# Rescheduling of the second half's transposed-input loads, the w2 preparation and the last-phase evacuation and output stages

A Trainium2 kernel in Tile, reviewed for correctness before it was run.

## The reference

~~~python
import jax, jax.numpy as jnp
from jax import lax
import numpy as np
D_MODEL = 1024
BATCH = 1
SEQ = 2048
DEPTH = 1
CHUNK = 64
D_MIX = D_MODEL
D_A = D_MIX // 2
D_B = D_MIX - D_A
A_HEADS = 4
A_BLOCK = 128
A_HEAD_DIM = D_A // A_HEADS
B_HEADS = 4
B_DK = D_B // 2
B_DV = D_B
B_HEAD_K = B_DK // B_HEADS
B_HEAD_V = B_DV // B_HEADS
B_GATE_RANK = 16
B_GATE_TAU = 16.0
D_FF = 4 * D_MODEL
D_IN = 2 * D_A + 2 * B_DK + 2 * B_DV + B_GATE_RANK
EPS = 1e-6
kernel_name = "hybrid_gmlp_gla_sqrelu_sandwich"
def rmsnorm(x, g):
    xf = x.astype(jnp.float32)
    xf = xf * lax.rsqrt(jnp.mean(xf * xf, axis=-1, keepdims=True) + EPS)
    return (xf * g.astype(jnp.float32)).astype(x.dtype)
def layernorm(x, g, b):
    xf = x.astype(jnp.float32)
    mu = jnp.mean(xf, axis=-1, keepdims=True)
    xc = xf - mu
    xf = xc * lax.rsqrt(jnp.mean(xc * xc, axis=-1, keepdims=True) + EPS)
    return (xf * g.astype(jnp.float32) + b.astype(jnp.float32)).astype(x.dtype)
def gmlp_mixer(zu, zv, ln_g, ln_b, ws, bs, out_g):
    bsz, s, _ = zu.shape
    u = jax.nn.gelu(zu)
    v = layernorm(jax.nn.gelu(zv), ln_g, ln_b)
    n_blk = s // A_BLOCK
    v = v.reshape(bsz, n_blk, A_BLOCK, A_HEADS, A_HEAD_DIM)
    pos = jnp.arange(A_BLOCK) // CHUNK
    mask = pos[:, None] >= pos[None, :]
    w = jnp.where(mask[None], ws, jnp.zeros_like(ws))
    mixed = jnp.einsum('hij,bnjhc->bnihc', w, v) + jnp.transpose(bs)[None, None, :, :, None]
    out = u * mixed.reshape(bsz, s, D_A)
    return rmsnorm(out, out_g)
def gla_mixer(zq, zk, zv, zg, zlr, gate_w, gate_b, out_g):
    dt = zq.dtype
    bsz, s, _ = zq.shape
    n_c = s // CHUNK
    f32 = jnp.float32
    q = zq.astype(f32) * (B_HEAD_K ** -0.5)
    k = zk.astype(f32)
    v = zv.astype(f32)
    log_a = jax.nn.log_sigmoid(zlr.astype(f32) @ gate_w.astype(f32) + gate_b.astype(f32)) / B_GATE_TAU
    def to_chunks(t, d):
        return jnp.transpose(t.reshape(bsz, n_c, CHUNK, B_HEADS, d), (0, 3, 1, 2, 4))
    q, k, log_a = to_chunks(q, B_HEAD_K), to_chunks(k, B_HEAD_K), to_chunks(log_a, B_HEAD_K)
    v = to_chunks(v, B_HEAD_V)
    cum = jnp.cumsum(log_a, axis=-2)
    last = cum[..., -1:, :]
    qe = q * jnp.exp(cum)
    ke = k * jnp.exp(-cum)
    kd = k * jnp.exp(last - cum)
    tril = jnp.tril(jnp.ones((CHUNK, CHUNK), dtype=bool))
    scores = jnp.einsum('bhnid,bhnjd->bhnij', qe, ke)
    scores = jnp.where(tril, scores, 0.0)
    o_intra = jnp.einsum('bhnij,bhnjv->bhniv', scores, v)
    upd = jnp.einsum('bhnjd,bhnjv->bhndv', kd, v)
    dec = jnp.exp(last[..., 0, :])
    def step(state, inp):
        d_c, u_c = inp
        return d_c[..., None] * state + u_c, state
    s0 = jnp.zeros((bsz, B_HEADS, B_HEAD_K, B_HEAD_V), f32)
    _, s_prev = lax.scan(step, s0, (jnp.moveaxis(dec, 2, 0), jnp.moveaxis(upd, 2, 0)))
    s_prev = jnp.moveaxis(s_prev, 0, 2)
    o_inter = jnp.einsum('bhnid,bhndv->bhniv', qe, s_prev)
    o = jnp.transpose(o_intra + o_inter, (0, 2, 3, 1, 4))
    o = o.reshape(bsz, s, B_HEADS, B_HEAD_V)
    o = rmsnorm(o, out_g.reshape(B_HEADS, B_HEAD_V)).reshape(bsz, s, B_DV)
    return (o * jax.nn.silu(zg.astype(f32))).astype(dt)
def setup_inputs(seed: int = 0) -> dict:
    key = jax.random.key(seed)
    ks = jax.random.split(key, 20)
    n = jax.random.normal
    def gain(k, d):
        return 1.0 + 0.05 * n(k, (DEPTH, d), jnp.float32)
    return {
        "x": n(ks[0], (BATCH, SEQ, D_MODEL), jnp.float32),
        "pre_mix_g": gain(ks[1], D_MODEL),
        "w_in": n(ks[2], (DEPTH, D_MODEL, D_IN), jnp.float32) * D_MODEL ** -0.5,
        "gmlp_ln_g": gain(ks[3], D_A),
        "gmlp_ln_b": 0.02 * n(ks[4], (DEPTH, D_A), jnp.float32),
        "gmlp_ws": n(ks[5], (DEPTH, A_HEADS, A_BLOCK, A_BLOCK), jnp.float32) * A_BLOCK ** -0.5,
        "gmlp_bs": 1.0 + 0.1 * n(ks[6], (DEPTH, A_HEADS, A_BLOCK), jnp.float32),
        "gmlp_out_g": gain(ks[7], D_A),
        "gla_gate_w": n(ks[8], (DEPTH, B_GATE_RANK, B_DK), jnp.float32) * B_GATE_RANK ** -0.5,
        "gla_gate_b": 0.5 * n(ks[9], (DEPTH, B_DK), jnp.float32),
        "gla_out_g": gain(ks[10], B_DV),
        "w_out": n(ks[11], (DEPTH, D_MIX, D_MODEL), jnp.float32) * D_MIX ** -0.5,
        "post_mix_g": gain(ks[12], D_MODEL),
        "pre_ff_g": gain(ks[13], D_MODEL),
        "w_ff1": n(ks[14], (DEPTH, D_MODEL, D_FF), jnp.float32) * D_MODEL ** -0.5,
        "w_ff2": n(ks[15], (DEPTH, D_FF, D_MODEL), jnp.float32) * D_FF ** -0.5,
        "post_ff_g": gain(ks[16], D_MODEL),
    }
def reference(x, pre_mix_g, w_in, gmlp_ln_g, gmlp_ln_b, gmlp_ws, gmlp_bs, gmlp_out_g,
              gla_gate_w, gla_gate_b, gla_out_g, w_out, post_mix_g, pre_ff_g,
              w_ff1, w_ff2, post_ff_g):
    cuts = [D_A, 2 * D_A, 2 * D_A + B_DK, 2 * D_A + 2 * B_DK,
            2 * D_A + 2 * B_DK + B_DV, 2 * D_A + 2 * B_DK + 2 * B_DV]
    h = x
    for l in range(DEPTH):
        y = rmsnorm(h, pre_mix_g[l])
        z = y @ w_in[l]
        zu, zv, zq, zk, zvb, zg, zlr = jnp.split(z, cuts, axis=-1)
        a = gmlp_mixer(zu, zv, gmlp_ln_g[l], gmlp_ln_b[l], gmlp_ws[l], gmlp_bs[l], gmlp_out_g[l])
        b = gla_mixer(zq, zk, zvb, zg, zlr, gla_gate_w[l], gla_gate_b[l], gla_out_g[l])
        m = jnp.concatenate([a, b], axis=-1) @ w_out[l]
        h = h + rmsnorm(m, post_mix_g[l])
        f = rmsnorm(h, pre_ff_g[l]) @ w_ff1[l]
        f = jnp.square(jax.nn.relu(f)) @ w_ff2[l]
        h = h + rmsnorm(f, post_ff_g[l])
    return h
_drawn_inputs = setup_inputs
def setup_inputs(seed=0):
    import zlib
    import numpy as np
    out = dict(_drawn_inputs(seed))
    spreads = {}
    factors = {'gmlp_ln_g': 10.357,
     'gmlp_ln_b': 25.083,
     'gla_out_g': 2.869,
     'gmlp_bs': 3.854,
     'gmlp_out_g': 2.971}
    for name, (base, spread) in spreads.items():
        noise = np.random.default_rng([zlib.crc32(name.encode()), seed]).standard_normal(out[name].shape)
        drawn = base * np.exp(spread * noise) if base else spread * noise
        out[name] = __import__('jax').numpy.asarray(drawn.astype(out[name].dtype))
    for name, factor in factors.items():
        out[name] = (out[name] * factor).astype(out[name].dtype)
    return out
~~~

## The kernel before

This version passed the check below.

Parts that the change does not touch are left out, as marked.

~~~python
from contextlib import ExitStack
import numpy as np
import concourse.bass as bass
import concourse.tile as tile
from concourse import mybir
from concourse._compat import with_exitstack
F32 = mybir.dt.float32
F32R = mybir.dt.float32r
U32 = mybir.dt.uint32
AF = mybir.ActivationFunctionType
ALU = mybir.AluOpType
PSUM = bass.MemoryType.PSUM
DRAM = bass.MemoryType.DRAM
P = 128
D = 1024
S = 2048
KT = D // P
DFF = 4 * D
EPS = 1e-6
TB = 512
NB = S // TB
TPB = TB // P
NT = S // P
NBIG = 36
NW = 6
NS = 5
NQ = 16
RP = 1024
NP = S // RP
H = RP // 2
NPAIR = H // P
NC = NQ // 2
NSP = 36
WINO = {"p1": ("a11", "b11", "A"), "p2": ("a12", "b21", "B"), "p3": ("s4", "b22", "C"), "p4": ("a22", "t4", "A"),
        "p5": ("s1", "t1", "C"), "p6": ("s2", "t2", "A"), "p7": ("s3", "t3", "A")}
FIRST = ("p1", "p2", "p6", "p5", "p7", "p4", "p3")
RIGHT = [WINO[n][1] for n in FIRST]
SECOND = ("p1", "p6", "p5", "p7", "p4", "p3", "p2")
GROUPS = {
# ... lines 40 to 46 left out
class Jobs:
    def __init__(self):
        self.queue = []
        self.active = []
        self.now = 0
    def add(self, *jobs):
        self.queue.extend(jobs)
    def step(self):
# ... lines 55 to 61 left out
        for x in self.active:
            if x[2] <= self.now:
                wait = next(x[1], None)
                if wait is None:
                    self.active.remove(x)
                else:
# ... lines 68 to 82 left out
):
# ... lines 84 to 86 left out
    cst = ctx.enter_context(tc.tile_pool(name="cst", bufs=1))
    dram = ctx.enter_context(tc.tile_pool(name="dram", bufs=1, space=DRAM))
    ps = ctx.enter_context(tc.tile_pool(name="ps", bufs=4, space=PSUM))
    wp = ctx.enter_context(tc.tile_pool(name="wp", bufs=1, reuse_waits="tile"))
    wqp = ctx.enter_context(ExitStack())
    wq = wqp.enter_context(tc.tile_pool(name="wq", bufs=1, side="right", reuse_waits="tile"))
    frp = ctx.enter_context(ExitStack())
    bigp = ctx.enter_context(ExitStack())
    big = bigp.enter_context(tc.tile_pool(name="big", bufs=1, reuse_waits="tile"))
    mixp = ctx.enter_context(ExitStack())
    mix = mixp.enter_context(tc.tile_pool(name="mix", bufs=1, side="right", reuse_waits="tile"))
    h_d = [dram.tile([P, D], F32, name=f"h_d{i}") for i in range(NT)]
    ht_d = [dram.tile([P, KT, TB], F32, name=f"ht_d{b}") for b in range(NB)]
    f_d = [[dram.tile([P, 2, D], F32, name=f"f_d{p}_{q}") for q in range(NQ)] for p in range(NP)]
    b_d = [[dram.tile([P, 4, H], F32, name=f"b_d{p}_{k}") for k in range(4)] for p in range(NP)]
    t_d = [{key: dram.tile([P, 2, 2, 512], F32, name=f"t_d{c}_{key}") for key in RIGHT} for c in range(NC)]
    mhalf = cst.tile([P, 4], F32, name="mhalf")
    v.memset(mhalf, -0.5)
    gpre = cst.tile([P, KT], F32, name="gpre")
    dma.dma_start(gpre, pre_mix_g)
    ident = cst.tile([P, P], F32, name="ident")
    outg = cst.tile([P, KT], F32, name="outg")
    fgt = cst.tile([P, KT], F32, name="fgt")
    def slot(name, dt=F32, tag="big"):
        return big.tile([P, 512], dt, name=name, tag=tag, bufs=4 if tag == "four" else NBIG)
    def split_lo(out_lo, src, hi):
        v.tensor_tensor(out_lo, src, hi.bitcast(F32), ALU.subtract)
    def mm3(ps, ahi, alo, bhi, blo, start, stop, **kw):
# ... lines 115 to 117 left out
    def bank(name, tag="mx"):
        return ps.tile([P, 512], F32, name=name, tag=tag)
    def rsqrt(small, ss, n, scale, name):
        r = small.tile([P, n], F32, name=f"rs_{name}", tag="rs", bufs=9)
# ... lines 122 to 124 left out
    lng = mix.tile([P, 512], F32, name="lng")
    lnb = mix.tile([P, 512], F32, name="lnb")
    gw = mix.tile([16, 256], F32, name="gw")
    gb = mix.tile([P, 256], F32, name="gb")
    wt = mix.tile([P, 512], F32, name="wt")
    bs = mix.tile([P, 4], F32, name="bs")
    msk = mix.tile([P, P], U32, name="msk")
    trif = mix.tile([P, 260], F32, name="trif")
    trir = mix.tile([P, 260], F32R, name="trir")
    stm = [mix.tile([P, 512], F32, name=f"stm{i}") for i in range(2)]
    qtm = [mix.tile([P, 512], F32, name=f"qtm{i}") for i in range(2)]
    pg = wp.tile([P, D], F32, name="pg", tag="pg")
# ... lines 137 to 154 left out
    def stage(name):
        return wp.tile([P, 512], F32, name=name, tag="ws", bufs=NS)
# ... lines 157 to 164 left out
    def load_w(name, src, cols, k, gain=None):
# ... lines 166 to 171 left out
        hi = wq.tile([P, 512], F32R, name=f"wh_{name}_{k}", tag="wh", bufs=NW)
        lo = wq.tile([P, 512], F32R, name=f"wl_{name}_{k}", tag="wl", bufs=NW)
# ... lines 174 to 180 left out
        return hi, lo
    def product(name, ks, lhs, rhs, evac, steps=1, before=None):
        pss = None
        for k in ks:
# ... lines 185 to 196 left out
    def stats_x(b):
        ss = mix.tile([P, 2, TPB], F32, name=f"ssx{b}", tag="ssx", bufs=2)
# ... lines 199 to 208 left out
        r = mix.tile([P, TPB], F32, name=f"rx{b}", tag="rx", bufs=2)
# ... lines 210 to 217 left out
    state = None
    def put(i, src, part):
        pt = bank(f"pt{i}_{part}")
        for k in range(4):
# ... lines 222 to 238 left out
    def gla(i):
# ... lines 240 to 243 left out
        lrt = mix.tile([16, P], F32, name=f"lrt{i}", tag="lrt", bufs=2)
# ... lines 245 to 248 left out
        xs = mix.tile([P, 256], F32, name=f"xs{i}", tag="xs", bufs=2)
        v.tensor_tensor(xs, p1[:, 0:256], gb, ALU.add)
        e = mix.tile([P, 256], F32, name=f"e{i}", tag="e", bufs=2)
# ... lines 252 to 255 left out
        lah = mix.tile([P, 256], F32R, name=f"lah{i}", tag="lah", bufs=2)
        lal = mix.tile([P, 256], F32R, name=f"lal{i}", tag="lal", bufs=2)
# ... lines 258 to 269 left out
        e1 = mix.tile([P, 256], F32, name=f"e1_{i}", tag="e1", bufs=1)
        e2 = mix.tile([P, 256], F32, name=f"e2_{i}", tag="e2", bufs=1)
        e3 = mix.tile([P, 256], F32, name=f"e3_{i}", tag="e3", bufs=1)
        dec = mix.tile([P, 4], F32, name=f"dec{i}", tag="dec", bufs=3)
# ... lines 274 to 277 left out
        qe = mix.tile([P, 256], F32, name=f"qe{i}", tag="qe", bufs=2)
        ke = mix.tile([P, 256], F32, name=f"ke{i}", tag="ke", bufs=2)
        kd = mix.tile([P, 256], F32, name=f"kd{i}", tag="kd", bufs=2)
# ... lines 281 to 288 left out
        kt = mix.tile([P, 256], F32, name=f"kt{i}", tag="kt", bufs=2)
# ... lines 290 to 306 left out
        if before is not None:
            sp = mix.tile([P, 256], F32, name=f"sp{i}", tag="sp", bufs=2)
# ... lines 309 to 311 left out
        if i < NT - 1:
# ... lines 313 to 317 left out
            state = mix.tile([P, 256], F32, name=f"st{i}", tag="st", bufs=2)
# ... lines 319 to 332 left out
        ss = mix.tile([P, 4], F32, name=f"sso{i}", tag="sso", bufs=2)
# ... lines 334 to 342 left out
    def jk(i, h):
        return mix.tile([P, P], F32, name=f"jo{i}_{h}", tag="jo", bufs=1)
    def spatial(i):
        vv = z["v", i]
        st = mix.tile([P, 6], F32, name=f"bn{i}", tag="bn", bufs=2)
        v.bn_stats(st, vv)
        mv = mix.tile([P, 2], F32, name=f"mv{i}", tag="mv", bufs=2)
# ... lines 350 to 363 left out
    def gate(i):
        u, vv = z.pop(("u", i)), z.pop(("v", i))
        v.tensor_tensor(u, u, vv, ALU.mult)
        ss = mix.tile([P, 1], F32, name=f"ssa{i}", tag="ssa", bufs=2)
# ... lines 368 to 372 left out
    def finish(b, part):
        while b >= 0 and any((i, part) not in ab for i in range(b * TPB, (b + 1) * TPB)):
            if not jobs.step():
                jobs.now += 1
    mm_out = {}
    sums_h = {}
    def out_evac(b, hf):
        def go(t, pst):
            i = b * TPB + t
            if hf == 0:
                h = wp.tile([P, D], F32, name=f"h{i}", tag="h", bufs=4)
                if t == 0:
                    sums_h[b] = wp.tile([P, 3, TPB], F32, name=f"ssm{b}", tag="ssm", bufs=2)
                mm_out[i] = (h, sums_h[b][:, :, t:t + 1])
            h, ss = mm_out[i]
            cs = slice(hf * 512, (hf + 1) * 512)
            a.activation(h[:, cs], pst, AF.Square, accum_out=ss[:, hf, :])
            v.tensor_tensor(h[:, cs], pst, pg[:, cs], ALU.mult)
        return go
    def hpost(i):
        b, t = i // TPB, i % TPB
        h, ss = mm_out.pop(i)
        xr = wp.tile([P, D], F32, name=f"xq{i}", tag="xr", bufs=4)
        with tc.issue_after(loads[f"{min(b + 1, NB - 1)}_k"]):
            dma.dma_start(xr, x[i * P:(i + 1) * P, :])
        v.tensor_tensor(ss[:, 0, :], ss[:, 0, :], ss[:, 1, :], ALU.add)
        r = rsqrt(wp, ss[:, 0, :], 1, 1.0 / D, f"m{i}")
        v.scalar_tensor_tensor(h, h, r, xr, ALU.mult, ALU.add)
        dma.dma_start(h_d[i], h)
        a.activation(xr, h, AF.Square, accum_out=ss[:, 2, :])
        r = rsqrt(wp, ss[:, 2, :], 1, 1.0 / D, f"h{i}")
        a.activation(xr, h, AF.Copy, scale=r)
        yield 3
        for hf in range(2):
# ... lines 407 to 410 left out
    def turn(i, xr, hf):
# ... lines 412 to 416 left out
        hs = wp.tile([P, 512], F32, name=f"hts{i}_{hf}", tag="hts", bufs=2)
        v.tensor_tensor(
            hs.rearrange("p (k t) -> p k t", k=4), pt.rearrange("p (k t) -> p k t", k=4),
            fgt[:, hf * 4:hf * 4 + 4].unsqueeze(2).broadcast_to([P, 4, P]), ALU.mult,
        )
        dma.dma_start(ht_d[b][:, hf * 4:hf * 4 + 4, t * P:(t + 1) * P],
                      hs.rearrange("p (k t) -> p k t", k=4))
    def row(t):
        return slice(t * P, (t + 1) * P)
    def plus(eng, out_, x_, y_):
        eng.tensor_tensor(out_, x_, y_, ALU.add)
    def minus(eng, out_, x_, y_):
        eng.tensor_tensor(out_, x_, y_, ALU.subtract)
    def sums(p, k):
        bs_ = []
        for c in range(2):
            st = wp.tile([P, D], F32, name=f"hs{p}_{k}_{c}", tag="xr", bufs=4)
            for n in range(2):
                dma.dma_start(st[:, n * H:(n + 1) * H], ht_d[2 * p + n][:, k + 4 * c, :])
            bs_.append((st[:, 0:H], st[:, H:RP]))
        (b11, b12), (b21, b22) = bs_
        t1, t2 = (wp.tile([P, 512], F32, name=f"ht{n}_{p}_{k}", tag="hts", bufs=2) for n in (1, 2))
        yield 1
        minus(v, t1, b12, b11)
        minus(v, t2, b22, t1)
        minus(v, b12, b22, b12)
        minus(v, b21, b21, t2)
        for n, t in enumerate((t1, t2, b12, b21)):
            dma.dma_start(b_d[p][k][:, n, :], t)
    ht = {}
    PAIRS = [(key, k) for key in RIGHT for k in range(4)]
    def read_ht(p, n, st):
        key, k = PAIRS[n]
        if key[0] == "t":
            dma.dma_start(st, b_d[p][k][:, int(key[1]) - 1, :])
        else:
            dma.dma_start(st, ht_d[2 * p + int(key[2]) - 1][:, k + 4 * (int(key[1]) - 1), :])
    def split_ht(p, n, st):
        key, k = PAIRS[n]
        pair = []
        for part in "hl":
            if 10 <= n < 20:
                pair.append(fr.tile([P, H], F32R, name=f"h{part}{p}_{key}_{k}", tag="ht", bufs=20))
            else:
                pair.append(slot(f"h{part}{p}_{key}_{k}", F32R))
        hi, lo = ht[p, key, k] = pair
        a.copy(hi, st)
        split_lo(lo, st, hi)
    def out_proj(b, steps=2, also=None):
        def before(hf, k):
# ... lines 467 to 479 left out
    def y(b):
        def part(k, t):
            if (b, k) not in ys:
                ys[b, k] = load_y(b, k)
            return tuple(z_[:, row(t)] for z_ in ys[b, k])
        return part
    def keep(b, key, func):
        def go(t, pst):
            i = b * TPB + t
            if key in "qk":
                zt = mix.tile([P, pst.shape[-1]], F32, name=f"z{key}_{i}", tag=f"z{key}", bufs=4)
            else:
                zt = slot(f"z{key}_{i}", tag="four" if key == "g" else "big")
            if func is None:
                v.tensor_scalar(zt, pst, rx[b][:, t:t + 1], None, ALU.mult)
            else:
                lookup(zt, pst, func, scale=rx[b][:, t:t + 1])
            z[key, i] = zt
        return go
    def group(b, g, func, before=None):
        product(f"{b}_{g}", range(KT), y(b), lambda k: load_w(f"{b}_{g}", w_in, GROUPS[g], k),
                keep(b, g, func), 2, before)
    for b in range(NB):
# ... lines 503 to 510 left out
        if b == NB - 1:
            jobs.add(*((lambda k=k: sums(0, k), 1) for k in range(4)))
        group(b, "vb", AF.Copy)
        if b == 0:
# ... lines 515 to 518 left out
        if b > 0:
            group(b, "g", AF.Silu, lambda k: finish(b - 1, 1) if k == KT - 1 else None)
        jobs.add(*((lambda i=i: gla(i), 2) for i in tiles))
        if b > 0:
            out_proj(b - 1)
            jobs.add(*((lambda i=i - TPB: hpost(i), 3) for i in tiles))
        group(b, "v", AF.Gelu_apprx_tanh)
        jobs.add(*((lambda i=i: spatial(i), 4) for i in tiles))
        if b < NB - 1:
            stats = stats_x(b + 1)
# ... lines 529 to 533 left out
            ys[b + 1, KT - 1] = load_y(b + 1, KT - 1)
        else:
            group(b, "u", AF.Gelu_apprx_tanh)
        finish(b, 3)
        jobs.add(*((lambda i=i: gate(i), 4) for i in tiles))
    fr = None
    begun_ht = []
    def ahead(hf, k):
        nonlocal fr
        if hf == 0 and k == 1:
            mixp.close()
            fr = frp.enter_context(tc.tile_pool(name="fr", bufs=1, side="right", reuse_waits="tile"))
        for _ in range(2 if hf or k == 3 else int(1 <= k < 3)):
            if len(begun_ht) < 20:
                n = len(begun_ht)
                st = slot(f"hr0_{n}", tag="four")
                read_ht(0, n, st)
                split_ht(0, n, st)
                begun_ht.append(n)
    out_proj(NB - 1, 4, ahead)
    ENG = mybir.EngineType
    first = ctx.enter_context(ExitStack())
    first.enter_context(tc.manual_schedule(engines={ENG.DVE, ENG.Activation, ENG.Pool, ENG.SP}))
    steps = [(p, q) for p in range(NP) for q in range(NQ)]
    NST = len(steps)
    seq = [(0, "p1")]
    for s in range(NST):
        seq += [(s, n) for n in FIRST[1:5]] + ([(s + 1, "p1")] if s + 1 < NST else []) + [(s, "p4"), (s, "p3")]
    at = {sn: i for i, sn in enumerate(seq)}
    todo = {}
    def plan(tick, fn, *args):
        todo.setdefault(tick, []).append((fn, args))
    def do(tick):
        for fn, args in todo.pop(tick, ()):
            fn(*args)
    wsrc, lhs = {}, {}
    def read_w1(s, n):
        p, q = steps[s]
        st = wp.tile([P, D], F32, name=f"w1s{s}_{n}", tag="xr", bufs=4)
        dma.dma_start(st, w1[2 * q + n])
        part = wsrc.setdefault(s, {})
        part[f"a{n + 1}1"], part[f"a{n + 1}2"] = st[:, 0:512], st[:, 512:D]
    def sum_w1(s, name):
        part = wsrc[s]
        if name == "s1":
            part[name] = stage(f"s1_{s}")
            plus(v, part[name], part["a21"], part["a22"])
        elif name == "s2":
            part[name] = stage(f"s2_{s}")
            minus(v, part[name], part["s1"], part["a11"])
        elif name == "s3":
            part[name] = part["a21"]
            minus(v, part[name], part["a11"], part["a21"])
        else:
            part[name] = part["s2"]
            minus(v, part[name], part["a12"], part["s2"])
    def split_w1(s, name):
        src = wsrc[s][name]
        hi = wq.tile([P, 512], F32R, name=f"wh_{s}_{name}", tag="wh", bufs=NW)
        lo = wq.tile([P, 512], F32R, name=f"wl_{s}_{name}", tag="wl", bufs=NW)
        a.copy(hi, src)
        split_lo(lo, src, hi)
        lhs[s, name] = hi, lo
    for s in range(NST):
        base = 7 * s + 1
        for n in FIRST:
            plan(at[s, n] - 4, split_w1, s, WINO[n][0])
        for name, t in (("s1", -6), ("s2", -5), ("s3", -3), ("s4", -2)):
            todo.setdefault(base + t, []).insert(0, (sum_w1, (s, name)))
        if s >= 2:
            plan(base - 14 - 1, read_w1, s, 0)
            plan(base - 14 + 2, read_w1, s, 1)
    last_h = {}
    sh = sums_h[NB - 1]
    def read_x(t):
        i = NT - TPB + t
        xr = fr.tile([P, D], F32, name=f"xq{i}", tag="w2s", bufs=3)
        dma.dma_start(xr, x[i * P:(i + 1) * P, :])
        last_h[t] = mm_out.pop(i)[0], xr
    def norm_m():
        v.tensor_tensor(sh[:, 0, :], sh[:, 0, :], sh[:, 1, :], ALU.add)
        last_h["r"] = rsqrt(wp, sh[:, 0, :], TPB, 1.0 / D, "m_last")
    def residual(t):
        h, xr = last_h[t]
        v.scalar_tensor_tensor(h, h, last_h["r"][:, t:t + 1], xr, ALU.mult, ALU.add)
        dma.dma_start(h_d[NT - TPB + t], h)
        a.activation(xr, h, AF.Square, accum_out=sh[:, 2, t:t + 1])
    def norm_h(t):
        last_h["rh", t] = rsqrt(wp, sh[:, 2, t:t + 2], 2, 1.0 / D, f"h_last{t}")
    def scale_h(t):
        h, xr = last_h[t]
        a.activation(xr, h, AF.Copy, scale=last_h["rh", t // 2 * 2][:, t % 2:t % 2 + 1])
    def turn_h(t, hf):
        turn(NT - TPB + t, last_h[t][1], hf)
    for tick, fn, *args in (
        (0, residual, 1), (0, norm_h, 0), (1, scale_h, 0), (1, residual, 2), (2, scale_h, 1), (3, turn_h, 0, 0),
        (3, turn_h, 0, 1), (3, read_x, 3), (4, turn_h, 1, 0), (4, turn_h, 1, 1), (6, residual, 3), (6, norm_h, 2),
        (7, scale_h, 2), (8, scale_h, 3), (9, turn_h, 2, 0), (9, turn_h, 2, 1), (10, turn_h, 3, 0),
        (10, turn_h, 3, 1),
    ):
        plan(tick, fn, *args)
    staged = {}
    def ht_in(p, n):
        staged[p, n] = slot(f"hr{p}_{n}", tag="four") if p else stage(f"hr{p}_{n}")
        read_ht(p, n, staged[p, n])
    def ht_split(p, n):
        split_ht(p, n, staged.pop((p, n)))
    for n in range(20, 28):
        plan((n - 20) // 2, ht_in, 0, n)
        plan((n - 20) // 2 + 1, ht_split, 0, n)
    for n in range(28):
        plan(at[NQ - 1, FIRST[n // 4]] + 1, ht_in, 1, n)
        plan(at[NQ - 1, FIRST[n // 4]] + 2, ht_split, 1, n)
    def sums_in(k):
        staged["s", k] = []
        for c in range(2):
            st = fr.tile([P, D], F32, name=f"hs1_{k}_{c}", tag="w2s", bufs=3)
            for n in range(2):
                dma.dma_start(st[:, n * H:(n + 1) * H], ht_d[2 + n][:, k + 4 * c, :])
            staged["s", k].append((st[:, 0:H], st[:, H:RP]))
    def sums_12(k):
        (b11, b12), (b21, b22) = staged["s", k]
        t1, t2 = (wp.tile([P, 512], F32, name=f"ht{n}_1_{k}", tag="hts", bufs=2) for n in (1, 2))
        minus(v, t1, b12, b11)
        minus(v, t2, b22, t1)
        staged["t", k] = t1, t2
    def sums_34(k):
        (b11, b12), (b21, b22) = staged.pop(("s", k))
        t1, t2 = staged["t", k]
        minus(v, b12, b22, b12)
        minus(v, b21, b21, t2)
        staged["t", k] = t1, t2, b12, b21
    def sums_out(k):
        for n, t in enumerate(staged.pop(("t", k))):
            dma.dma_start(b_d[1][k][:, n, :], t)
    for k in range(4):
        plan(13 + 5 * k, sums_in, k)
        plan(15 + 5 * k, sums_12, k)
        plan(16 + 5 * k, sums_34, k)
        plan(17 + 5 * k, sums_out, k)
    right = {}
    def read_w2(q, n):
        i = 2 * q + n
        st = fr.tile([P, D], F32, name=f"w2s{q}_{n}", tag="w2s", bufs=3)
        pool.dma_start(st, w2[i * P:(i + 1) * P, :])
        right[q, f"b{n + 1}1"], right[q, f"b{n + 1}2"] = st[:, 0:512], st[:, 512:D]
    def sum_w2(q, name):
        if name in ("t1", "t2"):
            right[q, name] = wp.tile([P, 512], F32, name=f"v{name}_{q}", tag="hts", bufs=2)
        x_, y_, z_ = {"t1": ("t1", "b12", "b11"), "t2": ("t2", "b22", "t1"), "t3": ("b12", "b22", "b12"),
                      "t4": ("b21", "b21", "t2")}[name]
        minus(v, right[q, x_], right[q, y_], right[q, z_])
        right[q, name] = right[q, x_]
    def split_w2(q, key):
        src = right[q, key]
        hi, lo = (slot(f"t{m}{q}_{key}", F32R, "four") for m in "hl")
        a.copy(hi, src)
        split_lo(lo, src, hi)
        pool.dma_start(t_d[q // 2][key][:, q % 2, 0, :], hi.bitcast(F32))
        pool.dma_start(t_d[q // 2][key][:, q % 2, 1, :], lo.bitcast(F32))
    away = range(at[NQ - 1, "p1"] + 1, at[NQ, "p2"] + 1)
    free = [t for t in range(36, len(seq)) if t not in away]
    for q in range(NQ):
        def when(j):
            return free[11 * q + j]
        if q == 0:
            plan(when(0) - 3, read_w2, 0, 0)
            plan(when(0) - 3, read_w2, 0, 1)
        for j, fn, name in (
            (0, sum_w2, "t1"), (1, split_w2, "b11"), (2, split_w2, "b21"), (3, sum_w2, "t2"), (4, split_w2, "t2"),
            (5, sum_w2, "t3"), (6, split_w2, "t1"), (7, split_w2, "t3"), (8, sum_w2, "t4"), (9, split_w2, "t4"),
            (10, split_w2, "b22"),
        ):
            plan(when(j), fn, q, name)
        if q + 1 < NQ:
            plan(when(2), read_w2, q + 1, 0)
            plan(when(8), read_w2, q + 1, 1)
    banks, us = {}, {}
    def squared(x_, from_):
        a.activation(x_, from_, AF.Relu)
        a.activation(x_, x_, AF.Square)
    def keep_f(s, n):
        p, q = steps[s]
        x_, y_ = us[s][2 * n:2 * n + 2]
        if s == 0:
            dma.dma_start(f_d[p][q][:, n, 0:H], x_)
            dma.dma_start(f_d[p][q][:, n, H:RP], y_)
        else:
            dma.dma_start(f_d[p][q][:, n, :], us[s][4][n])
    def tick(i):
        s, n = seq[i]
        name, key, chain = WINO[n]
        begun = (s, chain) in banks
        if not begun:
            banks[s, chain] = bank(f"pf{s}_{chain}", "mx" if chain == "B" else "mm")
        ps_ = banks[s, chain]
        hi, lo = lhs.pop((s, name))
        for k in range(4):
            sl = slice(k * P, (k + 1) * P)
            mm3(ps_, hi[:, sl], lo[:, sl], *ht[steps[s][0], key, k], k == 0 and not begun, k == 3,
                skip_group_check=True)
        if n == "p1":
            if s == 0:
                us[s] = [slot(f"u{m}", tag="four") for m in range(4)]
            else:
                joined = [wp.tile([P, D], F32, name=f"u{m}{s}", tag="h", bufs=4) for m in "xy"]
                us[s] = [x_[:, m * H:(m + 1) * H] for x_ in joined for m in range(2)] + [joined]
        u1, u4, u2, u3 = us[s][:4]
        if n == "p1":
            a.copy(u1, ps_)
        elif n == "p2":
            plus(v, u1, u1, ps_)
        elif n == "p6":
            a.copy(u2, ps_)
        elif n == "p7":
            a.copy(u3, ps_)
            plus(v, u3, u3, banks[s, "C"])
        elif n == "p4":
            squared(u4, ps_)
        elif n == "p3":
            plus(v, u2, u2, ps_)
        do(i)
        if n == "p2":
            squared(u1, u1)
        elif n == "p7":
            squared(u3, u3)
        elif n == "p3":
            squared(u2, u2)
        if n == "p4":
            plan(i + 1, keep_f, s, 0)
        elif n == "p3":
            plan(i + 1, keep_f, s, 1)
    for n in range(2):
        read_w1(0, n)
    for t in range(3):
        read_x(t)
    for n in range(2):
        read_w1(1, n)
    for i in sorted(j for j in todo if j < 0):
        do(i)
    norm_m()
    residual(0)
    for i in range(len(seq)):
        tick(i)
    for i in sorted(todo):
        do(i)
    first.close()
    frp.close()
    bigp.close()
    wqp.close()
    g = ctx.enter_context(tc.tile_pool(name="g", bufs=1, reuse_waits="tile"))
    gt = ctx.enter_context(tc.tile_pool(name="gt", bufs=1, side="right", reuse_waits="tile"))
    ga = ctx.enter_context(tc.tile_pool(name="ga", bufs=1, side="right", reuse_waits="tile"))
    pfg = wp.tile([P, D], F32, name="pfg", tag="pg")
    dma.dma_start(pfg, post_ff_g.partition_broadcast(P))
    chunks = [(p, c) for p in range(NP) for c in range(NC)]
    NCH = len(chunks)
    left, acc, fsrc, tts = {}, {}, {}, {}
    def read_f(m, n, kk):
        p, c = chunks[m]
        st = wp.tile([P, D], F32, name=f"f{m}_{n}_{kk}", tag="xr", bufs=4)
        dma.dma_start(st, f_d[p][2 * c + kk][:, n, :])
        part = fsrc.setdefault((m, kk), {})
        part[f"a{n + 1}1"], part[f"a{n + 1}2"] = st[:, 0:H], st[:, H:RP]
    def sum_f(m, name, kk):
        part = fsrc[m, kk]
        if name == "s1":
            part[name] = stage(f"r1_{m}_{kk}")
            plus(v, part[name], part["a21"], part["a22"])
        elif name == "s2":
            part[name] = stage(f"r2_{m}_{kk}")
            minus(v, part[name], part["s1"], part["a11"])
        elif name == "s3":
            part[name] = part["a21"]
            minus(v, part[name], part["a11"], part["a21"])
        else:
            part[name] = part["s2"]
            minus(v, part[name], part["a12"], part["s2"])
    def split_f(m, name, kk):
        src = fsrc[m, kk][name]
        hi = g.tile([P, H], F32R, name=f"sh{m}_{kk}_{name}", tag="s", bufs=NSP)
        lo = g.tile([P, H], F32R, name=f"sl{m}_{kk}_{name}", tag="s", bufs=NSP)
        a.copy(hi, src)
        split_lo(lo, src, hi)
        left[m, name, kk] = hi, lo
    def read_t(j):
        key = WINO[SECOND[j % 7]][1]
        tts[j] = gt.tile([P, 2, 2, 512], F32R, name=f"tt{j}", tag="tt", bufs=3)
        dma.dma_start(tts[j].bitcast(F32), t_d[chunks[j // 7][1]][key])
    PREP = (
        (0, split_f, "a11", 0), (1, split_f, "a11", 1), (2, sum_f, "s1", 0), (3, sum_f, "s1", 1),
        (4, sum_f, "s2", 0), (5, sum_f, "s2", 1), (6, split_f, "s2", 0), (7, split_f, "s2", 1),
        (8, split_f, "s1", 0), (9, split_f, "s1", 1), (10, sum_f, "s3", 0), (11, sum_f, "s3", 1),
        (12, sum_f, "s4", 0), (13, sum_f, "s4", 1), (14, split_f, "s3", 0), (15, split_f, "s3", 1),
        (16, split_f, "a12", 0), (17, split_f, "a12", 1), (18, split_f, "a22", 0), (19, split_f, "a22", 1),
        (21, split_f, "s4", 0), (23, split_f, "s4", 1),
    )
    READ = ((18, 0, 0), (19, 0, 1), (20, 1, 0), (21, 1, 1))
    SHIFT = {NC: 12, NC + 1: 9, NC + 2: 6, NC + 3: 3}
    todo2 = {}
    def plan2(slot_, fn, *args):
        todo2.setdefault(slot_, []).append((fn, args))
    for m in range(1, NCH):
        o = 28 * (m - 1) + SHIFT.get(m, 0)
        for n, fn, name, kk in PREP:
            plan2(o + n, fn, m, name, kk)
        if m + 1 < NCH:
            for n, half, kk in READ:
                plan2(o + n, read_f, m + 1, half, kk)
    for n in range(2):
        for kk in range(2):
            read_f(0, n, kk)
    read_t(0)
    read_t(1)
    for n, fn, name, kk in PREP:
        fn(0, name, kk)
    for n in range(2):
        for kk in range(2):
            read_f(1, n, kk)
    ctx.enter_context(tc.manual_schedule(engines={ENG.DVE, ENG.Activation, ENG.Pool, ENG.SP}))
    halves, res = {}, {}
    tail, soon = [], []
    def read_h(i, early=False):
        if early:
            res[i] = [g.tile([P, 512], F32, name=f"hr{i}_{hf}", tag="s", bufs=NSP) for hf in range(2)]
            for hf in range(2):
                dma.dma_start(res[i][hf], h_d[i][:, hf * 512:(hf + 1) * 512])
        else:
            st = wp.tile([P, D], F32, name=f"hr{i}", tag="h", bufs=4)
            pool.dma_start(st, h_d[i])
            res[i] = st[:, 0:512], st[:, 512:D]
    def square_sum(i, hf):
        if (i, "ss") not in halves:
            halves[i, "ss"] = g.tile([P, 2], F32, name=f"ssf{i}", tag="ssf", bufs=8)
        jq = wp.tile([P, 512], F32, name=f"jq{i}_{hf}", tag="hts", bufs=2)
        a.activation(jq, halves[i, hf], AF.Square, accum_out=halves[i, "ss"][:, hf:hf + 1])
    def root(i):
        ss = halves[i, "ss"]
        v.tensor_tensor(ss[:, 0:1], ss[:, 0:1], ss[:, 1:2], ALU.add)
        halves[i, "r"] = rsqrt(g, ss[:, 0:1], 1, 1.0 / D, f"f{i}")
    def scale(i, hf):
        cs = slice(hf * 512, (hf + 1) * 512)
        x_ = halves[i, hf]
        v.scalar_tensor_tensor(x_, x_, halves[i, "r"], pfg[:, cs], ALU.mult, ALU.mult)
    def give(i, hf, eng):
        plus(eng, res[i][hf], res[i][hf], halves[i, hf])
        queue = pool if eng is pool else dma
        queue.dma_start(out[i * P:(i + 1) * P, hf * 512:(hf + 1) * 512], res[i][hf])
    def weigh(i, hf):
        cs = slice(hf * 512, (hf + 1) * 512)
        pool.tensor_tensor(halves[i, hf], halves[i, hf], pfg[:, cs], ALU.mult)
    def finish_row(i, hf):
        v.scalar_tensor_tensor(res[i][hf], halves[i, hf], halves[i, "r"], res[i][hf], ALU.mult, ALU.add)
        dma.dma_start(out[i * P:(i + 1) * P, hf * 512:(hf + 1) * 512], res[i][hf])
    def pair_up(i):
        scale(i, 1)
        give(i, 0, pool)
        give(i, 1, pool)
    def evac(m, n, r, ps_):
        p, c = chunks[m]
        x_ = acc.get((p, n, r))
        if c == 0:
            acc[p, n, r] = ga.tile([P, 512], F32, name=f"acc{p}_{n}_{r}", tag="acc", bufs=28)
            a.copy(acc[p, n, r], ps_)
            return
        plus(v, x_, x_, ps_)
        if c < NC - 1:
            return
        i, j = p * 2 * NPAIR + r, p * 2 * NPAIR + NPAIR + r
        if n in ("p1", "p6", "p5"):
            y_ = acc[p, {"p1": "p2", "p6": "p3", "p5": "p7"}[n], r]
            plus(v, y_, y_, x_)
            return
        row_, hf = {"p7": (j, 1), "p4": (j, 0), "p3": (i, 1), "p2": (i, 0)}[n]
        halves[row_, hf] = x_
        square_sum(row_, hf)
        done = hf == 0
        if done:
            soon.append((root, row_))
        if p < NP - 1:
            if done:
                tail.extend(((scale, row_, 0), (pair_up, row_)))
            return
        if n != "p2":
            weigh(row_, hf)
        if n == "p4":
            soon.extend(((finish_row, row_, 0), (finish_row, row_, 1)))
        elif n == "p2":
            soon.extend(((finish_row, row_, 1), (scale, row_, 0), (give, row_, 0, v)))
    slot_ = 0
    for m, (p, c) in enumerate(chunks):
        banks = {}
        for n7, n in enumerate(SECOND):
            name, key, chain = WINO[n]
            j = 7 * m + n7
            if j + 2 < 7 * NCH:
                read_t(j + 2)
            tt = tts.pop(j)
            for r in range(NPAIR):
                begun = (chain, r) in banks
                if not begun:
                    banks[chain, r] = bank(f"po{m}_{chain}_{r}", "mm" if chain == "A" else "mx")
                rs = slice(r * P, (r + 1) * P)
                for kk in range(2):
                    hi, lo = left[m, name, kk]
                    mm3(banks[chain, r], hi[:, rs], lo[:, rs], tt[:, kk, 0, :], tt[:, kk, 1, :],
                        kk == 0 and not begun, kk == 1, skip_group_check=True)
                for fn, args in todo2.pop(slot_, ()):
                    fn(*args)
                for fn, *args in soon:
                    fn(*args)
                soon.clear()
                evac(m, n, r, banks[chain, r])
                if tail and c < NC - 1:
                    fn, *args = tail.pop(0)
                    fn(*args)
                    if len(tail) % 2 == 0 and len(tail) // 2 < 7:
                        nth = 7 - len(tail) // 2
                        if 2 <= nth < 6:
                            read_h(p * 0 + nth - 2)
                if c == NC - 1 and n7 == 3:
                    read_h(p * 2 * NPAIR + NPAIR + r)
                if c == NC - 1 and n7 == 4 and p == NP - 1:
                    read_h(p * 2 * NPAIR + r, True)
                slot_ += 1
    for fn, *args in soon:
        fn(*args)
def _constants():
    tau = 16.0
    j, i = np.arange(P)[:, None], np.arange(P)[None, :]
    mid = 64
    tri = np.zeros((P, 256), np.float32)
    tri[:, :P] = np.where((i >= mid) & (j >= mid) & (j <= i), 1 / tau, 0) - np.where(
# ... lines 967 to 972 left out
    mask = (j <= i).astype(np.uint32)
    return tri, sel, mask, np.eye(P, dtype=np.float32)
def kernel(x, pre_mix_g, w_in, gmlp_ln_g, gmlp_ln_b, gmlp_ws, gmlp_bs, gmlp_out_g, gla_gate_w, gla_gate_b,
           gla_out_g, w_out, post_mix_g, pre_ff_g, w_ff1, w_ff2, post_ff_g):
    import concourse.bacc as bacc
    from concourse.bass_utils import run_bass_kernel_spmd
    def c(z):
        return np.ascontiguousarray(z)
    x2 = c(np.asarray(x)[0])
    tri, sel, mask, ident = _constants()
# ... lines 983 to 1006 left out
    aps = [nc.dram_tensor(f"in_{n}", z.shape, mybir.dt.from_np(z.dtype), kind="ExternalInput").ap()
           for n, z in ins.items()]
    out = nc.dram_tensor("out_0", (S, D), F32, kind="ExternalOutput").ap()
    with tile.TileContext(nc) as tc:
        trunk(tc, *aps, out)
    r = run_bass_kernel_spmd(nc, [{f"in_{n}": z for n, z in ins.items()}], core_ids=[0])
    return r.results[0]["out_0"].reshape(1, S, D)
~~~

## The change

The change smooths the hand-written schedule of the Winograd feed-forward part. The reads of the second row half's transposed input start earlier and go through three staging buffers, with the splits placed first in their ticks. The w2 preparation is packed into ten ticks per q instead of eleven and starts later. In the last phase each PSUM evacuation comes before the low-part splits, the first chunk's `a11` parts go into idle `h` buffers, and the row finishing is spread over slots with one common sequence.

~~~diff
--- before.py
+++ after.py
@@ -633,18 +633,29 @@
     ):
         plan(tick, fn, *args)
     staged = {}
     def ht_in(p, n):
-        staged[p, n] = slot(f"hr{p}_{n}", tag="four") if p else stage(f"hr{p}_{n}")
-        read_ht(p, n, staged[p, n])
+        if p == 0:
+            st = stage(f"hr{p}_{n}")
+        elif n % 12 < 4:
+            st = slot(f"hr{p}_{n}", tag="four")
+        elif n % 12 < 6:
+            st = wp.tile([P, 512], F32, name=f"hr{p}_{n}", tag="hts", bufs=2)
+        else:
+            if n % 2 == 0:
+                staged["two"] = fr.tile([P, D], F32, name=f"hr{p}_{n}", tag="w2s", bufs=3)
+            st = staged["two"][:, n % 2 * H:(n % 2 + 1) * H]
+        staged[p, n] = st
+        read_ht(p, n, st)
     def ht_split(p, n):
         split_ht(p, n, staged.pop((p, n)))
     for n in range(20, 28):
         plan((n - 20) // 2, ht_in, 0, n)
         plan((n - 20) // 2 + 1, ht_split, 0, n)
     for n in range(28):
-        plan(at[NQ - 1, FIRST[n // 4]] + 1, ht_in, 1, n)
-        plan(at[NQ - 1, FIRST[n // 4]] + 2, ht_split, 1, n)
+        plan(at[NQ - 1, FIRST[n // 4 - 3]] + 2 if n >= 12 else at[NQ - 1, "p1"] + n // 6, ht_in, 1, n)
+    for n in range(28):
+        todo.setdefault(at[NQ - 1, FIRST[n // 4]] + 2, []).insert(n % 4, (ht_split, (1, n)))
     def sums_in(k):
         staged["s", k] = []
         for c in range(2):
             st = fr.tile([P, D], F32, name=f"hs1_{k}_{c}", tag="w2s", bufs=3)
@@ -691,24 +702,28 @@
         split_lo(lo, src, hi)
         pool.dma_start(t_d[q // 2][key][:, q % 2, 0, :], hi.bitcast(F32))
         pool.dma_start(t_d[q // 2][key][:, q % 2, 1, :], lo.bitcast(F32))
     away = range(at[NQ - 1, "p1"] + 1, at[NQ, "p2"] + 1)
-    free = [t for t in range(36, len(seq)) if t not in away]
+    free = [t for t in range(44, len(seq)) if t not in away]
     for q in range(NQ):
         def when(j):
-            return free[11 * q + j]
+            return free[10 * q + j]
         if q == 0:
             plan(when(0) - 3, read_w2, 0, 0)
             plan(when(0) - 3, read_w2, 0, 1)
         for j, fn, name in (
-            (0, sum_w2, "t1"), (1, split_w2, "b11"), (2, split_w2, "b21"), (3, sum_w2, "t2"), (4, split_w2, "t2"),
-            (5, sum_w2, "t3"), (6, split_w2, "t1"), (7, split_w2, "t3"), (8, sum_w2, "t4"), (9, split_w2, "t4"),
-            (10, split_w2, "b22"),
+            (0, sum_w2, "t1"), (1, split_w2, "b11"), (2, split_w2, "b21"), (2, sum_w2, "t2"), (3, sum_w2, "t3"),
+            (4, split_w2, "t2"), (5, split_w2, "t1"), (6, sum_w2, "t4"), (7, split_w2, "t3"), (8, split_w2, "t4"),
+            (9, split_w2, "b22"),
         ):
             plan(when(j), fn, q, name)
         if q + 1 < NQ:
-            plan(when(2), read_w2, q + 1, 0)
-            plan(when(8), read_w2, q + 1, 1)
+            if when(10) - when(9) > 1:
+                plan(when(10) - 2, read_w2, q + 1, 0)
+                plan(when(10) - 2, read_w2, q + 1, 1)
+            else:
+                plan(when(2), read_w2, q + 1, 0)
+                plan(when(8), read_w2, q + 1, 1)
     banks, us = {}, {}
     def squared(x_, from_):
         a.activation(x_, from_, AF.Relu)
         a.activation(x_, x_, AF.Square)
@@ -781,10 +796,10 @@
     frp.close()
     bigp.close()
     wqp.close()
     g = ctx.enter_context(tc.tile_pool(name="g", bufs=1, reuse_waits="tile"))
+    ga = ctx.enter_context(tc.tile_pool(name="ga", bufs=1, side="right", reuse_waits="tile"))
     gt = ctx.enter_context(tc.tile_pool(name="gt", bufs=1, side="right", reuse_waits="tile"))
-    ga = ctx.enter_context(tc.tile_pool(name="ga", bufs=1, side="right", reuse_waits="tile"))
     pfg = wp.tile([P, D], F32, name="pfg", tag="pg")
     dma.dma_start(pfg, post_ff_g.partition_broadcast(P))
     chunks = [(p, c) for p in range(NP) for c in range(NC)]
     NCH = len(chunks)
@@ -808,52 +823,66 @@
             minus(v, part[name], part["a11"], part["a21"])
         else:
             part[name] = part["s2"]
             minus(v, part[name], part["a12"], part["s2"])
-    def split_f(m, name, kk):
+    def high_f(m, name, kk):
         src = fsrc[m, kk][name]
-        hi = g.tile([P, H], F32R, name=f"sh{m}_{kk}_{name}", tag="s", bufs=NSP)
-        lo = g.tile([P, H], F32R, name=f"sl{m}_{kk}_{name}", tag="s", bufs=NSP)
+        if (m, name) == (0, "a11"):
+            st = wp.tile([P, RP], F32R, name=f"s{m}_{kk}_{name}", tag="h", bufs=4)
+            hi, lo = st[:, 0:H], st[:, H:RP]
+        else:
+            hi = g.tile([P, H], F32R, name=f"sh{m}_{kk}_{name}", tag="s", bufs=NSP)
+            lo = g.tile([P, H], F32R, name=f"sl{m}_{kk}_{name}", tag="s", bufs=NSP)
         a.copy(hi, src)
-        split_lo(lo, src, hi)
         left[m, name, kk] = hi, lo
+    def low_f(m, name, kk):
+        hi, lo = left[m, name, kk]
+        split_lo(lo, fsrc[m, kk][name], hi)
     def read_t(j):
         key = WINO[SECOND[j % 7]][1]
         tts[j] = gt.tile([P, 2, 2, 512], F32R, name=f"tt{j}", tag="tt", bufs=3)
         dma.dma_start(tts[j].bitcast(F32), t_d[chunks[j // 7][1]][key])
     PREP = (
-        (0, split_f, "a11", 0), (1, split_f, "a11", 1), (2, sum_f, "s1", 0), (3, sum_f, "s1", 1),
-        (4, sum_f, "s2", 0), (5, sum_f, "s2", 1), (6, split_f, "s2", 0), (7, split_f, "s2", 1),
-        (8, split_f, "s1", 0), (9, split_f, "s1", 1), (10, sum_f, "s3", 0), (11, sum_f, "s3", 1),
-        (12, sum_f, "s4", 0), (13, sum_f, "s4", 1), (14, split_f, "s3", 0), (15, split_f, "s3", 1),
-        (16, split_f, "a12", 0), (17, split_f, "a12", 1), (18, split_f, "a22", 0), (19, split_f, "a22", 1),
-        (21, split_f, "s4", 0), (23, split_f, "s4", 1),
+        (0, "split", "a11", 0), (1, "split", "a11", 1), (2, "sum", "s1", 0), (3, "sum", "s1", 1),
+        (4, "sum", "s2", 0), (5, "sum", "s2", 1), (6, "split", "s2", 0), (7, "split", "s2", 1),
+        (8, "split", "s1", 0), (9, "split", "s1", 1), (10, "sum", "s3", 0), (11, "sum", "s3", 1),
+        (12, "sum", "s4", 0), (13, "sum", "s4", 1), (14, "split", "s3", 0), (15, "split", "s3", 1),
+        (16, "split", "a12", 0), (17, "split", "a12", 1), (18, "split", "a22", 0), (19, "split", "a22", 1),
+        (21, "split", "s4", 0), (23, "split", "s4", 1),
     )
     READ = ((18, 0, 0), (19, 0, 1), (20, 1, 0), (21, 1, 1))
-    SHIFT = {NC: 12, NC + 1: 9, NC + 2: 6, NC + 3: 3}
+    SHIFT = {NC: 12, NC + 1: 12, NC + 2: 9, NC + 3: 6, NC + 4: 3}
     todo2 = {}
     def plan2(slot_, fn, *args):
         todo2.setdefault(slot_, []).append((fn, args))
     for m in range(1, NCH):
         o = 28 * (m - 1) + SHIFT.get(m, 0)
-        for n, fn, name, kk in PREP:
-            plan2(o + n, fn, m, name, kk)
+        for n, what, name, kk in PREP:
+            if what == "sum":
+                plan2(o + n, sum_f, m, name, kk)
+            else:
+                plan2((o + n, 0), high_f, m, name, kk)
+                plan2(o + n, low_f, m, name, kk)
         if m + 1 < NCH:
             for n, half, kk in READ:
                 plan2(o + n, read_f, m + 1, half, kk)
     for n in range(2):
         for kk in range(2):
             read_f(0, n, kk)
     read_t(0)
     read_t(1)
-    for n, fn, name, kk in PREP:
-        fn(0, name, kk)
+    for n, what, name, kk in PREP:
+        if what == "sum":
+            sum_f(0, name, kk)
+        else:
+            high_f(0, name, kk)
+            low_f(0, name, kk)
     for n in range(2):
         for kk in range(2):
             read_f(1, n, kk)
     ctx.enter_context(tc.manual_schedule(engines={ENG.DVE, ENG.Activation, ENG.Pool, ENG.SP}))
     halves, res = {}, {}
-    tail, soon = [], []
+    tail, soon = [], {}
     def read_h(i, early=False):
         if early:
             res[i] = [g.tile([P, 512], F32, name=f"hr{i}_{hf}", tag="s", bufs=NSP) for hf in range(2)]
             for hf in range(2):
@@ -874,22 +903,11 @@
     def scale(i, hf):
         cs = slice(hf * 512, (hf + 1) * 512)
         x_ = halves[i, hf]
         v.scalar_tensor_tensor(x_, x_, halves[i, "r"], pfg[:, cs], ALU.mult, ALU.mult)
-    def give(i, hf, eng):
+    def give(i, hf, eng, queue):
         plus(eng, res[i][hf], res[i][hf], halves[i, hf])
-        queue = pool if eng is pool else dma
         queue.dma_start(out[i * P:(i + 1) * P, hf * 512:(hf + 1) * 512], res[i][hf])
-    def weigh(i, hf):
-        cs = slice(hf * 512, (hf + 1) * 512)
-        pool.tensor_tensor(halves[i, hf], halves[i, hf], pfg[:, cs], ALU.mult)
-    def finish_row(i, hf):
-        v.scalar_tensor_tensor(res[i][hf], halves[i, hf], halves[i, "r"], res[i][hf], ALU.mult, ALU.add)
-        dma.dma_start(out[i * P:(i + 1) * P, hf * 512:(hf + 1) * 512], res[i][hf])
-    def pair_up(i):
-        scale(i, 1)
-        give(i, 0, pool)
-        give(i, 1, pool)
     def evac(m, n, r, ps_):
         p, c = chunks[m]
         x_ = acc.get((p, n, r))
         if c == 0:
@@ -906,21 +924,17 @@
             return
         row_, hf = {"p7": (j, 1), "p4": (j, 0), "p3": (i, 1), "p2": (i, 0)}[n]
         halves[row_, hf] = x_
         square_sum(row_, hf)
-        done = hf == 0
-        if done:
-            soon.append((root, row_))
+        if hf:
+            return
+        soon.setdefault(slot_ + 1, []).append((root, row_))
         if p < NP - 1:
-            if done:
-                tail.extend(((scale, row_, 0), (pair_up, row_)))
-            return
-        if n != "p2":
-            weigh(row_, hf)
-        if n == "p4":
-            soon.extend(((finish_row, row_, 0), (finish_row, row_, 1)))
-        elif n == "p2":
-            soon.extend(((finish_row, row_, 1), (scale, row_, 0), (give, row_, 0, v)))
+            tail.extend(((scale, row_, 1), (give, row_, 1, v, pool), (scale, row_, 0), (give, row_, 0, v, pool)))
+        else:
+            eng = pool if row_ == j else v
+            soon.setdefault(slot_ + 2, []).extend((
+                (scale, row_, 1), (give, row_, 1, eng, dma), (scale, row_, 0), (give, row_, 0, eng, dma)))
     slot_ = 0
     for m, (p, c) in enumerate(chunks):
         banks = {}
         for n7, n in enumerate(SECOND):
@@ -937,28 +951,30 @@
                 for kk in range(2):
                     hi, lo = left[m, name, kk]
                     mm3(banks[chain, r], hi[:, rs], lo[:, rs], tt[:, kk, 0, :], tt[:, kk, 1, :],
                         kk == 0 and not begun, kk == 1, skip_group_check=True)
+                for fn, args in todo2.pop((slot_, 0), ()):
+                    fn(*args)
+                evac(m, n, r, banks[chain, r])
                 for fn, args in todo2.pop(slot_, ()):
                     fn(*args)
-                for fn, *args in soon:
+                for fn, *args in soon.pop(slot_, ()):
                     fn(*args)
-                soon.clear()
-                evac(m, n, r, banks[chain, r])
-                if tail and c < NC - 1:
-                    fn, *args = tail.pop(0)
-                    fn(*args)
-                    if len(tail) % 2 == 0 and len(tail) // 2 < 7:
-                        nth = 7 - len(tail) // 2
-                        if 2 <= nth < 6:
-                            read_h(p * 0 + nth - 2)
+                for _ in range((2 if slot_ % 4 == 3 else 1) if c < NC - 1 else 0):
+                    if tail:
+                        fn, *args = tail.pop(0)
+                        fn(*args)
+                        nth = 8 - len(tail) // 4
+                        if len(tail) % 4 == 0 and 2 <= nth < 6:
+                            read_h(nth - 2)
                 if c == NC - 1 and n7 == 3:
                     read_h(p * 2 * NPAIR + NPAIR + r)
                 if c == NC - 1 and n7 == 4 and p == NP - 1:
                     read_h(p * 2 * NPAIR + r, True)
                 slot_ += 1
-    for fn, *args in soon:
-        fn(*args)
+    for t in sorted(soon):
+        for fn, *args in soon[t]:
+            fn(*args)
 def _constants():
     tau = 16.0
     j, i = np.arange(P)[:, None], np.arange(P)[None, :]
     mid = 64
~~~

## The check

The check is the build for the chip, then a run in the instruction-level simulator with its race detector on. The run must end, and the outputs must be finite and agree with the reference within bounds. The ways it can end:

A. it passes
B. a data race: two accesses to the same memory (SBUF, PSUM or DRAM) that nothing orders, a PSUM bank conflict among them
C. a semaphore race: a wait that different increments can meet, or an increment or clear that is not ordered with a wait and can change what the wait sees
D. deadlock or hang: instructions wait on each other for ever, whether the build finds the cycle, the simulator stops, or the run times out
E. NaN or inf turns up in an output or on the way
F. wrong values: finite, but they differ from the reference by more than the check allows
G. a read of memory that was never written or still holds another tile's data, or an access out of bounds
H. the build refuses the kernel: no space, an operand or instruction that the hardware rules do not allow, or a check of the builder such as low-precision accumulation
I. the chip stops the program with an error

## The review, before the run

**Tick arithmetic.** `seq` gives `at[s,"p1"] = 7s-2` for s ≥ 1 and `at[s,"p2"] = 7s+1`. So `at[15,"p1"] = 103`, `at[16,"p2"] = 113` and `len(seq) = 224`. `away` is 104..113, and `free` is 44..103 (60 ticks) followed by 114..223.

**New input loads, among themselves.**
- `ht_in` runs for n = 0..5 at 103, 6..11 at 104, 12..15 at 105, 16..19 at 108, 20..23 at 109 and 24..27 at 110.
- Splits run at 105, 108, 109, 110, 111, 113 and 114, put ahead of other work by `insert(n % 4, ...)`.
- `four` holds 0..3, then 12..15 after the splits at 105, then 24..27 after the splits at 110.
- `hts` holds 4, 5, then 16, 17 after 108.
- `w2s` holds three pairs, refilled after 108 and 109.
- Within this group every slot is released before it is wanted again.

**New input loads against w2 preparation.** This is the place that deserves the least trust.
- With `free[10 * q + j]`, q = 5 takes `free[50..59]`, ticks 94..103. Its j = 9 entry, `(9, split_w2, "b22")`, lands on tick 103. Tick 103 is not in `away`.
- `plan` appends, and the `ht_in` plans are made earlier in the code than the w2 plans. In `do(103)`, `ht_in(1, 0..3)` therefore precedes `split_w2(5, "b22")`.
- `slot(..., tag="four")` has `bufs=4`. The four `hr1_0..3` tiles are first written by their DMAs and take all four slots.
- `split_w2` then wants two more: `hi, lo = (slot(f"t{m}{q}_{key}", F32R, "four") for m in "hl")`. Its `a.copy(hi, src)` needs a slot from `hr1_0..3`.
- Those slots are released only by `ht_split(1, 0..3)` at tick 105, whose first instruction is another `a.copy` on ScalarE.
- `manual_schedule` names `ENG.Activation`, so the tick-105 copy stays behind the tick-103 copy. The earlier copy waits for a slot that only the later copy can release.
- First writes within a tag follow code order, so `th5_b22` cannot take a slot ahead of `hr1_0..3`.
- The old plan avoided this. Its w2 split at 103 came before the `four` loads at 104, and `away` kept w2 splits out until 114.
- The new `when(10) - when(9) > 1` branch moves only the next `read_w2` calls, to tick 112. It leaves the split at 103.

**Other w2 work.** `t1` and `t2` of q = 5 leave `hts` by tick 100. `w2s5_1` is last read by the blocked split at 103. The reads at 112 wait for splits at 111 and 113, which is acyclic. The reordered sums keep their inputs: `t2` before `t4`, and `b21` split before it is overwritten.

**Last phase.**
- `s` slots: the peak is 36 at slots 19 and 23 of a chunk, equal to `NSP`. The matmuls that free them come earlier. Chunk 0's `a11` sits in `h`, which lowers demand.
- Shifted preparation: at shift 12, `s4` is ready at 28m+7, before its use at 28m+20. `s3` is ready at 28m-1, before 28m+12.
- `xr`: the `READ` entries at 18..21 follow the splits of `a12` and `a22` that release the same buffers.
- `acc`: the tail has 32 entries, popped at five per four slots. The new half's `p7` at slot 12 comes after 15 pops, and `p2` row 3 at slot 27 after all 32.
- `read_h(0..3)` come after 8, 12, 16 and 20 pops, ahead of the matching `give`.
- `soon` is keyed by slot. `root` precedes `scale`, and leftovers are drained in order.
- PSUM: chain A keeps four `mm` banks, and chains B and C use `mx`. Evacuating earlier in program order adds no wait.
- Operand shapes and dtypes match the old code, and the arithmetic matches it up to rounding. Swapping `ga` and `gt` changes placement and, with `reuse_waits="tile"`, which earlier users their tiles wait for.

The remaining doubt is whether the manual schedule is strict program order on ScalarE. The whole tick design rests on that, and if it is strict the cycle is certain.

A 8%, B 2%, C 1%, D 83%, E 1%, F 1%, G 2%, H 2%, I 0%.
Forecast: D.

## The result

The version deadlocked.

~~~text
DeadlockException: Deadlock detected!
Tile th5_b22_10880 (needed by I-10882, InstTensorCopy from kernel.py::701) is waiting for a slot of tag 'four' of pool 'big' (bufs=4); all of that tag's slots are held by hr1_0_10868, hr1_1_10870, hr1_2_10872, hr1_3_10874.
Tile hr1_10_10911 (needed by I-10912, InstDMACopy from kernel.py::451) is waiting for a slot of tag 'w2s' of pool 'fr' (bufs=3); all of that tag's slots are held by hr1_6_10905, hr1_8_10908, w2s5_1_10591.
If the tiles on a line above must be live at the same time, raise bufs= for their tag or give some of them another tag.
  line 1026, in kernel: with tile.TileContext(nc) as tc:
~~~

## The repair

A later version passed the same check. Against the failing version:

~~~diff
--- before.py
+++ after.py
@@ -646,19 +646,19 @@
             st = staged["two"][:, n % 2 * H:(n % 2 + 1) * H]
         staged[p, n] = st
         read_ht(p, n, st)
     def ht_split(p, n):
         split_ht(p, n, staged.pop((p, n)))
     for n in range(20, 28):
         plan((n - 20) // 2, ht_in, 0, n)
         plan((n - 20) // 2 + 1, ht_split, 0, n)
     for n in range(28):
-        plan(at[NQ - 1, FIRST[n // 4 - 3]] + 2 if n >= 12 else at[NQ - 1, "p1"] + n // 6, ht_in, 1, n)
+        plan(at[NQ - 1, FIRST[n // 4 - 3]] + 2 if n >= 12 else at[NQ - 1, "p1"] + 1 + n // 8, ht_in, 1, n)
     for n in range(28):
         todo.setdefault(at[NQ - 1, FIRST[n // 4]] + 2, []).insert(n % 4, (ht_split, (1, n)))
     def sums_in(k):
         staged["s", k] = []
         for c in range(2):
             st = fr.tile([P, D], F32, name=f"hs1_{k}_{c}", tag="w2s", bufs=3)
             for n in range(2):
                 dma.dma_start(st[:, n * H:(n + 1) * H], ht_d[2 + n][:, k + 4 * c, :])
             staged["s", k].append((st[:, 0:H], st[:, H:RP]))
~~~

## Why

**The fault.** Two pieces of planned work meet on tick 103 and share the tag `four`, which has `bufs=4`.

- From `seq`, `at[s, "p1"]` is 7s − 2 for s ≥ 1, so `at[NQ - 1, "p1"]` is 103.
- The changed line plans the early loads at `at[NQ - 1, "p1"] + n // 6`, which puts n = 0..5 on tick 103. `elif n % 12 < 4:` gives n = 0..3 the tag `four`.
- `away` is 104..113, so tick 103 is still open to w2 work. `free` starts at 44, so `free[59]` is 103. With `free[10 * q + j]`, that index is q = 5, j = 9, which is `(9, split_w2, "b22")`.
- `plan` appends, and the `ht_in` plans stand above the w2 plans. Within tick 103 the loads are therefore emitted before the split.

**Code order of holder and waiter.** The holders `hr1_0` to `hr1_3` come first and take all four slots with their DMAs. The waiter `th5_b22` comes next: `a.copy(hi, src)` in `split_w2` needs a slot, and `tl5_b22` would need another. The readers that release the holders come last: `ht_split(1, 0..3)`, at tick 105.

Each of those readers begins with `a.copy(hi, st)` on the same engine. `manual_schedule` lists `ENG.Activation`, so the copy of tick 105 stays behind the copy of tick 103. The copy of `b22` waits for a slot whose release needs a later copy on its own engine. This is the first line of the message.

**The second line is a consequence.** `hr1_10` is loaded at tick 104 and is the third pair to want `w2s`, which has three buffers. Two are held by `hr1_6` and `hr1_8`. The third is `w2s5_1`, which holds the source of `b22` for q = 5. Its last reader is the split that is stuck, so this wait would end if the first one did.

**The repair.** One expression changes: `at[NQ - 1, "p1"] + 1 + n // 8`. Loads n = 0..5 move to tick 104, where n = 6 and 7 already were, and n = 8..11 move to tick 105.

- The split of `b22` at 103 now stands before the four `four` loads. It takes its slots first, and its copy, subtract and two DMAs release them without any later work.
- The same split also frees `w2s5_1` before `hr1_10` asks for it.
- At tick 105 the splits of n = 0..3 are at the front of the list through `insert(n % 4, ...)`, so the loads of n = 12..15 find `four` being released.

This cures the cycle by changing the order; no `bufs` or tag was altered. The `+ 1` does the work. The move from `n // 6` to `n // 8` only redistributes the loads over 104 and 105. Keeping `n // 6` with the `+ 1` would also put every `four` load after the split (not run).

**Not involved.** The `high_f`/`low_f` split, `soon` keyed by slot, `SHIFT`, the swap of `ga` and `gt` and the new tail are the same in the version that passed.

**Not settled.** Nothing shown times the old plan against the new. The message does not print the engine's instruction order; the strict order on ScalarE is read from the `manual_schedule` call and agrees with the two tiles named.

## On a chip

The tool message shows the exception raised where `tc` is closed, during the build, so no program for a chip came out. If the same order and waits were issued to a chip it should hang as well, because the Trainium skill's PSUM page says the ScalarE queue is strictly first in, first out, and the copy at its head would wait for one behind it; this was not run.

## The review in hindsight

The review was right in the cause and in the letter. The deciding step was to turn both plans into tick numbers: `at[15,"p1"] = 103`, and `free[59]`, also 103, for `(9, split_w2, "b22")` of q = 5. It then asked which is emitted first within the tick, and answered from the order of the `plan` calls.

It counted four slots against four loads plus two split tiles, and followed the release to `ht_split` at tick 105 on the same engine. The first line of the tool's message names `th5_b22` and these four loads.

It also noted that "`w2s5_1` is last read by the blocked split at 103", which explains the second line of the message, though it did not draw the wait of `hr1_10` from it. The doubt it left open was whether ScalarE keeps program order; the deadlock agrees with that order, though the message does not print it. Its checks of the last phase fit the later pass, which left those lines unchanged.

## What to carry to other kernels

When a hand-planned schedule moves a load earlier, compute its new tick and list everything else on that tick that draws on the same tag, in the order in which the plan calls append it. A window that keeps other users away, such as `away` here, has to be checked again when the load it protects moves. If loads fill every slot of a tag, no later instruction that first writes a new tile of that tag may stand ahead of all their releasing readers on those readers' own in-order engine. When a deadlock message lists several waits, look for one whose holder is freed by another blocked instruction; it may be only a consequence.
